# A change to a kernel

A Trainium2 kernel in raw Bass. Each change is traced through the code before it is run; then its result is given, and at the end why.

## The inputs

From the reference program:

~~~python
D_MODEL = 2048
BATCH = 1
SEQ = 512
DEPTH = 1
DEC_BATCH = 8
DEC_SEQ = 4
PAST_LEN = 2048
PAGE_SIZE = 128
MIX_WIDTH = D_MODEL
MLA_WIDTH = MIX_WIDTH // 2
CMLP_WIDTH = MIX_WIDTH - MLA_WIDTH
V_HEAD = 128
MLA_HEADS = MLA_WIDTH // V_HEAD
QK_NOPE = 128
QK_ROPE = 64
Q_RANK = 512
KV_RANK = 256
CHUNK = 128
CMLP_GW = 128
CMLP_GROUPS = CMLP_WIDTH // CMLP_GW
D_IN = Q_RANK + KV_RANK + QK_ROPE + 2 * CMLP_WIDTH
MEM_LEN = 256
MEM_HEADS = 4
MEM_HD = 128
MEM_INNER = MEM_HEADS * MEM_HD
D_FF = 4 * D_MODEL
Q_BLOCK = 128
ROPE_THETA = 10000.0
EPS = 1e-6
MLA_SCALE = (QK_NOPE + QK_ROPE) ** -0.5
kernel_name = 'hymba_mla_chunkmlp_decoder_step'
~~~

The reference program's inputs, by name, type and shape:

~~~text
x_prompt: float32 [1, 512, 2048]
x_sample: float32 [8, 4, 2048]
cache_kv_latent: float32 [1, 160, 128, 256]
cache_k_rope: float32 [1, 160, 128, 64]
cache_mem_k: float32 [1, 8, 256, 4, 128]
cache_mem_v: float32 [1, 8, 256, 4, 128]
page_table: int32 [8, 16]
mem_prompt: float32 [1, 256, 2048]
norm_mix_g: float32 [1, 2048]
w_in: float32 [1, 2048, 2880]
q_norm_g: float32 [1, 512]
w_q_up: float32 [1, 512, 1536]
kv_norm_g: float32 [1, 256]
w_uk: float32 [1, 256, 8, 128]
w_uv: float32 [1, 256, 8, 128]
v_norm_g: float32 [1, 1024]
w_spatial: float32 [1, 8, 128, 128]
b_spatial: float32 [1, 8, 128]
attn_out_g: float32 [1, 1024]
cmlp_out_g: float32 [1, 1024]
w_out: float32 [1, 2048, 2048]
norm_mem_g: float32 [1, 2048]
mem_in_g: float32 [1, 2048]
w_mem_q: float32 [1, 2048, 512]
w_mem_k: float32 [1, 2048, 512]
w_mem_v: float32 [1, 2048, 512]
w_mem_o: float32 [1, 512, 2048]
norm_ffn_g: float32 [1, 2048]
w_ffn_up: float32 [1, 2048, 8192]
w_ffn_down: float32 [1, 8192, 2048]
final_norm_g: float32 [2048]
~~~

## The kernel

This version passes the check below. Parts that the changes do not touch are left out, as marked.

~~~python
from contextlib import ExitStack
import concourse.bass as bass
from concourse import mybir
F32 = mybir.dt.float32
F32R = mybir.dt.float32r
I32 = mybir.dt.int32
ALU = mybir.AluOpType
ACT = mybir.ActivationFunctionType
AX = mybir.AxisListType.X
P = 128
D = 2048
KD = D // P
NP, NB, TS = 512, 8, 4
NS = NB * TS
TOK = NP + NS
HALF = TOK // 2
HEADS, ROPE, RT = 8, 64, 2
PAST, PAGE = 2048, 128
PAGES = PAST // PAGE
QUART = PAGES // 4
MEM, MH = 256, 4
MB = MEM // P
FFN_CHUNKS, CHUNK_TILES = 8, 8
EPS = 1e-6
MLA_SCALE = float((128 + ROPE) ** -0.5)
MEM_SCALE = float(128 ** -0.5)
PASSES = ((0, 0), (0, 1), (1, 0))
Z_Q, Z_KV, Z_PE, Z_V, Z_U, Z_TILES = 0, 4, 6, 7, 15, 23
U_IN, U_MEMK, U_MEMV = 0, 46, 54
U_QUP, U_KV, U_OUT, U_MEMQ, U_MEMO, U_FFN = 62, 68, 72, 104, 112, 120
UNITS = U_FFN + FFN_CHUNKS * 32
# ... lines 32 to 41 left out
GAINS = {}
# ... lines 43 to 48 left out
C_ID, C_ONE, C_COS, C_SIN = 0, 128, 256, 256 + TOK
C_CAUSAL = C_SIN + TOK
C_TRIL = C_CAUSAL + 128
C_BLOCK = C_TRIL + 128
C_NEW = C_BLOCK + NS
N_CONST = C_NEW + NB * NS
class Chain:
    def __init__(self, eng, sem):
        self.eng, self.sem, self.n, self.loop = eng, sem, 0, None
    def __call__(self, ins):
        ins.then_inc(self.sem, 1)
        self.n += 1
        self.eng.wait_ge(self.sem, self.n if self.loop is None else self.loop + self.n)
    def enter(self, i, per):
        self.base, self.per, self.n0 = self.n, per, self.n
        self.loop, self.n = i * per + self.base, 0
# ... lines 65 to 71 stand in the diff
        ARENA = 16512
        del arena
        at_end = [ARENA]
        def place(name, shape, dt, at):
            size = 4
            for s in shape[1:]:
                size *= s
            assert at % 32 == 0 and at + size <= 229344, (name, at, size)
            return nc.alloc_sbuf_tensor_at(name, shape, dt, offset=at)
        def fixed(name, shape, dt=F32):
            t = place(name, shape, dt, at_end[0])
            size = 4
            for s in shape[1:]:
                size *= s
            at_end[0] += (size + 31) // 32 * 32
            return t
        def sem(name):
            return ctx.enter_context(nc.semaphore(name))
        RAW = fixed("raw", [P, 4, 8, 128])
# ... lines 91 to 99 stand in the diff
        PES = fixed("k_rope_sample", [ROPE, NS])
        KNAT = fixed("latent_sample_rows", [NS, RT * 128])
        HM = fixed("head_max", [P, 4])
        HN = fixed("head_bias", [P, 4])
        HS = fixed("head_sum", [P, 4])
# ... lines 105 to 118 stand in the diff
        T = TOK * 4
        XG = place("xg", [P, 2, KD, TOK], F32R, TB)
        Z = place("z", [P, Z_TILES, TOK], F32, TB + 32 * T)
        X = place("x", [P, KD, TOK], F32, TB + 32 * T)
# ... lines 123 to 131 left out
        KVH = place("latent_split", [P, 2, RT, TOK], F32R, TB + 50176)
        PEH = place("k_rope_split", [P, 2, NP], F32R, TB + 58880)
        VT = place("v_rows", [P, 4, 1024], F32, TB)
        VTS = place("v_rows_sample", [NS, 1024], F32, TB + 16384)
        Q = place("q_heads", [P, 12, TOK], F32, TB + 60 * T)
# ... lines 137 to 143 stand in the diff
        VH = place("v_head_split", [P, 2, 4, 128], F32R, TB + 24576)
        NAT = place("page_rows", [P, PAGES, 256], F32, TB + 28672)
        PTH = []
        off = 45056
# ... lines 148 to 154 stand in the diff
        QM = place("mem_q", [P, MH, TOK], F32, TB + 48 * T)
        QMH = [place(f"mem_q_split{s}", [P, 2, NP], F32R, TB + 113152 + 4096 * s) for s in range(2)]
        PTM = place("mem_probs_t", [P, 2, MB, NP], F32R, TB + 121344)
        KMR = place("mem_k_raw", [P, MH, MEM], F32, TB + 129536)
# ... lines 159 to 161 left out
        CK = place("cache_k_sb", [P, NB, MH, MEM], F32, TB)
        CV = place("cache_v_sb", [P, NB, MB, 512], F32, TB + 32768)
# ... lines 164 to 167 left out
        PSUM = ctx.enter_context(nc.psum_tensor("psum", [P, 8, 512], F32))
        ident, ones = C[:, C_ID:C_ID + 128], C[:, C_ONE:C_ONE + 128]
        P_AT = (0, 128, 384, 768)
        ld_c, ld_g, ld_m, ld_sp, ld_uk, ld_uv, ld_x2, ld_mk, ld_ck, ld_pg = [
# ... lines 172 to 178 stand in the diff
        vch = sem("vector_steps")
        xg_hi, xg_lo = sem("split_hi"), sem("split_lo")
        sq, added, stat_sum, root, rstd = [sem(n) for n in "squared added squares_summed rooted rstd_ready".split()]
        eps_ok = sem("eps_ready")
        m_scaled, m_hi, m_lo = sem("mem_scaled"), sem("mem_hi"), sem("mem_lo")
        q_n, kv_n, pe_n, v_n = sem("q_normed"), sem("latent_normed"), sem("k_rope_ready"), sem("v_normed")
        gelu = sem("gelu_done")
        pj_hi, pj_lo = sem("proj_hi"), sem("proj_lo")
        tr, tr_out = sem("transposed"), sem("transposed_out")
# ... lines 188 to 200 stand in the diff
        msc, mnb, mex, mpn, mpt, mpth, mptl, mpv, mo = [
            sem(n) for n in ("mem_scored mem_bias_ready mem_exp mem_probs_ready mem_probs_t mem_probs_t_hi "
                             "mem_probs_t_lo mem_valued mem_head_out").split()]
        cs = sem("mem_sample_pe")
        cd = sem("mem_sample_dve")
        ca = sem("mem_sample_act")
        oh, olo = sem("mem_out_hi"), sem("mem_out_lo")
        fsq = sem("ffn_squared")
        ks_ok, half_used, sum_ok = sem("sample_latents_kept"), sem("unit_half_used"), sem("residual_squares_summed")
        h_lo = sem("ffn_hidden_lo")
# ... lines 211 to 249 stand in the diff
            sp.wait_ge(st_y, 64)
        @block.gpsimd
        def _(pool):
            pool.sem_inc(w_lo, 4)
            with pool.Fori(0, UNITS // 4) as i:
                for s in range(4):
                    pool.wait_ge(w_hi, i * 4 + (s + 1))
                    nc.gpsimd.tensor_tensor(HL[s % 2][:, 1, :, :], RAW[:, s, :, :], HL[s % 2][:, 0, :, :].bitcast(F32),
                                            ALU.subtract).then_inc(w_lo, 1)
# ... lines 259 to 264 stand in the diff
            act.dma_start(C[:, :], consts).then_inc(ld_c, 16)
            act.dma_start(MR[:, :, :], mem_t).then_inc(ld_m, 16)
            act.dma_start(PTAB[:, :], pages).then_inc(ld_pg, 16)
            act.dma_start(WT[:, :, :], w_sp_t).then_inc(ld_sp, 16)
            act.dma_start(W4[:, :, :], w_sp_4).then_inc(ld_sp, 16)
            act.dma_start(BS[:, :, :], b_sp).then_inc(ld_sp, 16)
            def hi(n):
                act.wait_ge(ld_w[n % 4], 16 * (n // 4 + 1))
                if n >= 2:
                    act.wait_ge(w_used, n - 1)
                nc.scalar.copy(HL[n % 2][:, 0, :, :], RAW[:, n % 4, :, :]).then_inc(w_hi, 1)
            def hi_loop(i, k, first, per=4):
                n = first + k
                act.wait_ge(ld_w[n % 4], (i * (per // 4) + (n // 4 + 1)) * 16)
                act.wait_ge(w_used, i * per + (n - 1))
                nc.scalar.copy(HL[n % 2][:, 0, :, :], RAW[:, n % 4, :, :]).then_inc(w_hi, 1)
            def square(name, k, src, w=TOK):
                if k == 0:
# ... lines 283 to 285 left out
                    nc.scalar.activation(ACC[:, 0:w], src, ACT.Square).then_inc(sq, 1)
# ... lines 287 to 291 left out
                nc.scalar.activation(TMP[k % 2][:, 0:w], src, ACT.Square).then_inc(sq, 1)
            def sqrt(name, dst, bank, width, w, free):
# ... lines 294 to 296 left out
                if w == TOK:
                    src = PSUM[:, bank:bank + 2, 0:HALF]
                    out = dst[:, :].rearrange("p (a n) -> p a n", a=2)
                else:
                    src, out = PSUM[:, bank, 0:w], dst[:, 0:w]
                nc.scalar.activation(out, src, ACT.Sqrt, bias=EPSC[:, 0:1], scale=1.0 / width).then_inc(root, 1)
            act.wait_ge(ld_g, 16)
            for k in range(KD):
                act.wait_ge(ld_x[k // 4], 16)
                nc.scalar.activation(XG[:, 0, k, :], X[:, k, :], ACT.Copy, scale=G[:, k:k + 1]).then_inc(xg_hi, 1)
# ... lines 307 to 358 left out
            def proj_hi(dst, src, ready, value):
                act.wait_ge(ready, value)
                nc.scalar.copy(dst, src).then_inc(pj_hi, 1)
# ... lines 362 to 369 left out
            act.dma_start(kv_t, Z[:, Z_KV:Z_KV + RT, :]).then_inc(st_out, 16)
            act.dma_start(pe_t, Z[0:ROPE, Z_PE, :]).then_inc(st_out, 16)
# ... lines 372 to 377 left out
            act.dma_start(WUK[:, :, :], w_uk_t).then_inc(ld_uk, 16)
# ... lines 379 to 393 left out
            sqrt("c", RX, 6, 1024, TOK, [(kv_n, 2)])
            for n in range(66, 72):
                hi(n)
            act.wait_ge(qabs_out, 2)
# ... lines 398 to 406 stand in the diff
                        last = nc.scalar.activation(PR[:, P_AT[qb]:P_AT[qb] + n], PSUM[:, qb, 0:n], ACT.Exp,
# ... lines 408 to 421 stand in the diff
                    act.wait_ge(pvs, NB + 1)
                nc.scalar.copy(XG[:, 0, k, :], Z[:, Z_U + k, :]).then_inc(a_hi, 1)
            act.wait_ge(uvs_out, 1)
            for k in range(8):
                square("a", k, Q[:, k, :])
            sqrt("a", RX, 6, 1024, TOK, [(c_n, 8)])
            hi(74)
            for k in range(8):
                act.wait_ge(a_n, k + 1)
                nc.scalar.copy(XG[:, 0, 8 + k, :], Q[:, k, :]).then_inc(a_hi, 1)
            act.wait_ge(a_lo, 16)
            act.dma_start(X[:, :, :], x_t).then_inc(ld_x2, 16)
# ... lines 434 to 442 left out
            def split_hi(name, first):
                for k in range(KD):
                    act.wait_ge(w_used, first)
                    act.wait_ge(t_out, {"x2": G_MEMQ, "x3": G_FFN}[name])
                    nc.scalar.activation(XG[:, 0, k, :], X[:, k, :], ACT.Copy,
                                         scale=G[:, GAINS[name] + k:GAINS[name] + k + 1]).then_inc(xg_hi, 1)
            split_hi("x2", U_MEMQ)
            act.wait_ge(ld_mk, 32)
            nc.scalar.copy(KMH[:, 0, :, :], KMR[:, :, :]).then_inc(kmh, 1)
            hi(106)
            nc.scalar.copy(VMH[:, 0, :, :], VMR[:, :, :]).then_inc(kmh, 1)
# ... lines 454 to 460 left out
            for h in range(MH):
# ... lines 462 to 464 left out
                nc.scalar.copy(QMH[h % 2][:, 0, :], QM[:, h, 0:NP]).then_inc(qmh, 1)
                act.wait_ge(mnb, h + 1)
                for qb in range(4):
                    last = nc.scalar.activation(PM[:, qb, :], PSUM[:, qb, 0:MEM], ACT.Exp, bias=HN[:, qb:qb + 1],
                                                scale=MEM_SCALE, accum_out=HS[:, qb:qb + 1])
                last.then_inc(mex, 1)
                for mb in range(MB):
                    act.wait_ge(mpt, 2 * h + mb + 1)
                    nc.scalar.copy(PTM[:, 0, mb, :], PSUM[:, 4 + mb, :]).then_inc(mpth, 1)
            act.wait_ge(cd, 3)
            nc.scalar.activation(PMS[:, 0:256], PMS[:, 0:256], ACT.Exp, scale=MEM_SCALE).then_inc(ca, 1)
            for k in range(MH):
                act.wait_ge(cd, 6)
                nc.scalar.copy(OMH[:, 0, k, :], QM[:, k, :]).then_inc(oh, 1)
# ... lines 479 to 507 left out
        def _(dve):
            step = Chain(dve, vch)
            tt, ts, stt = nc.vector.tensor_tensor, nc.vector.tensor_scalar, nc.vector.scalar_tensor_tensor
# ... lines 511 to 564 left out
            def rope(t):
# ... lines 566 to 653 left out
            for j in range(2, 12):
                q_out(j)
                if j == 5:
                    invert("c", RX)
                    for k in range(8):
                        g = GAINS["c"] + k
                        stt(Z[:, Z_U + k, :], Z[:, Z_U + k, :], G[:, g:g + 1], RX[:, :], ALU.mult, ALU.mult)\
                            .then_inc(c_n, 1)
            dve.wait_ge(t_out, G_QUP + 12)
            dve.wait_ge(st_out, 48)
            for h in range(4):
                dve.wait_ge(sc, h + 1)
                g = G_KV + h
                nc.vector.tensor_copy(KK[:, h, :], PSUM[:, 2 * (g % 2), :]).then_inc(t_out, 1)
            for j in range(2):
                rope(Q[:, 8 + j, :]).then_inc(q_ready, 1)
                dve.wait_ge(q_ready, j + 1)
            for kb in range(4):
                dve.wait_ge(sc, 5 + kb)
                g = G_KV + 4 + kb
                nc.vector.tensor_copy(VV[:, kb, 0:512], PSUM[:, 2 * (g % 2), :]).then_inc(t_out, 1)
            for j in range(2, 4):
                rope(Q[:, 8 + j, :]).then_inc(q_ready, 1)
                dve.wait_ge(q_ready, j + 1)
            for h in range(4, 8):
                dve.wait_ge(sc, 9 + h - 4)
                g = G_KV + 8 + h - 4
                nc.vector.tensor_copy(KK[:, h, :], PSUM[:, 2 * (g % 2), :]).then_inc(t_out, 1)
            for kb in range(4):
                dve.wait_ge(sc, 13 + kb)
# ... lines 684 to 690 left out
            for h in range(HEADS):
                src = Q[ROPE * (h % 2):ROPE * (h % 2) + ROPE, 8 + h // 2, NP:TOK].rearrange("p (b t) -> p b t", b=NB)
                last = nc.vector.tensor_copy(QRS[:, :, h, :], src)
            step(last)
            nc.vector.memset(PTH[3][:, 0, 0:128].bitcast(F32), 0.0)
            step(nc.vector.memset(PTH[3][:, 1, 0:128].bitcast(F32), 0.0))
            dve.wait_ge(qabs_out, 2)
            dve.wait_ge(t_out, G_KV + 16)
            def stage_qk(h, pair, hp, link):
                r = slice(ROPE * hp, ROPE * hp + ROPE)
# ... lines 701 to 781 stand in the diff
                tt(XG[:, 1, k, :], Z[:, Z_U + k, :], XG[:, 0, k, :].bitcast(F32), ALU.subtract).then_inc(a_lo, 1)
            dve.wait_ge(uvs, 1)
            nc.vector.tensor_copy(Q[:, 0:HEADS, NP:TOK], PSUM[:, 4, 0:HEADS * NS].rearrange("p (h s) -> p h s", h=HEADS))\
                .then_inc(uvs_out, 1)
            accumulate("a")
            invert("a", RX)
            for k in range(8):
                g = GAINS["a"] + k
                stt(Q[:, k, :], Q[:, k, :], G[:, g:g + 1], RX[:, :], ALU.mult, ALU.mult).then_inc(a_n, 1)
            for k in range(8):
                dve.wait_ge(a_hi, 9 + k)
                tt(XG[:, 1, 8 + k, :], Q[:, k, :], XG[:, 0, 8 + k, :].bitcast(F32), ALU.subtract).then_inc(a_lo, 1)
            def residual_loop(first_g, done, units_per_pair, trips, tiles=2):
                with dve.Fori(0, trips) as i:
                    step.enter(i, 2 * tiles)
                    for k in range(tiles):
# ... lines 798 to 801 left out
                        tt(x2, x2, banks(g), ALU.add).then_inc(t_out, 1)
# ... lines 803 to 812 left out
            dve.sem_inc(sum_ok, 1)
            split_lo("x2", 16)
            dve.wait_ge(kmh, 1)
            tt(KMH[:, 1, :, :], KMR[:, :, :], KMH[:, 0, :, :].bitcast(F32), ALU.subtract).then_inc(kml, 1)
            dve.wait_ge(kmh, 2)
            tt(VMH[:, 1, :, :], VMR[:, :, :], VMH[:, 0, :, :].bitcast(F32), ALU.subtract).then_inc(kml, 1)
            invert("x2", RX)
            for h in range(MH):
                g = G_MEMQ + h
                dve.wait_ge(w_used, U_MEMQ + 2 * h + 2)
                tt(two(QM[:, h, :]), banks(g), two(RX[:, :]), ALU.mult).then_inc(t_out, 1)
            for h in range(MH):
# ... lines 825 to 829 left out
                ts(HN[:, :], HM[:, :], -MEM_SCALE, None, ALU.mult).then_inc(mnb, 1)
# ... lines 831 to 846 left out
            ts(MDG[:, 0:128], ident, MQ[:, 0:1], None, ALU.mult).then_inc(cd, 1)
# ... lines 848 to 853 left out
            tt(MXM[:, 256:384], PMS[:, 0:128], PMS[:, 128:256], ALU.add).then_inc(cd, 1)
# ... lines 855 to 860 left out
            nc.vector.tensor_copy(QM[:, :, NP:TOK].rearrange("p h (b t) -> p h b t", b=NB),
                                  PSUM[:, 5, 0:128].rearrange("p (b h t) -> p h b t", b=NB, h=MH)).then_inc(cd, 1)
            for k in range(MH):
                dve.wait_ge(oh, k + 1)
                tt(OMH[:, 1, k, :], QM[:, k, :], OMH[:, 0, k, :].bitcast(F32), ALU.subtract).then_inc(olo, 1)
            step(nc.vector.memset(ACC[:, :], 0.0))
            residual_loop(G_MEMO, ((half_used, 7), (w_used, U_MEMO + 1)), 1, 8)
            dve.sem_inc(sum_ok, 1)
            split_lo("x3", 32)
            invert("x3", RX)
            with dve.Fori(0, FFN_CHUNKS) as c:
                with dve.Fori(0, CHUNK_TILES // 2) as p:
                    for t in range(2):
# ... lines 874 to 877 left out
                        stt(two(TMP[0][:, :]), banks(g), 0.0, two(RX[:, :]), ALU.max, ALU.mult).then_inc(t_out, 1)
# ... lines 879 to 881 left out
                        ts(hh, hs, 1.0, None, ALU.mult).then_inc(h_lo, 1)
                        dve.wait_ge(h_lo, j * 2 + 1)
                        tt(H[:, 1, bass.ds(p * 2 + t, 1), :], hs, hh.bitcast(F32), ALU.subtract).then_inc(h_lo, 1)
                with dve.Fori(0, 4) as p:
                    for t in range(4):
                        g = G_FFN + CHUNK_TILES + t
                        xs = X[:, bass.ds(p * 4 + t, 1), :].rearrange("p a (b n) -> p (a b) n", b=2)
                        dve.wait_ge(w_used, c * 32 + p * 4 + (U_FFN + 16 + t + 1))
                        tt(xs, xs, banks(g), ALU.add).then_inc(t_out, 1)
            accumulate("x4")
            invert("x4", RX)
            for k in range(KD):
                g = GAINS["x4"] + k
                stt(X[:, k, :], X[:, k, :], G[:, g:g + 1], RX[:, :], ALU.mult, ALU.mult).then_inc(y_ok, 1)
# ... lines 896 to 904 stand in the diff
                    for half in range(2):
                        last = mm(PSUM[:, s + half, 0:HALF], HL[slot][:, wp, blk, :],
                                  src[:, xp, k, HALF * half:HALF * (half + 1)],
                                  start=start and n == 0, stop=stop and n == 2)
                return last
            def wide_tile(g, n, i=None, per=0, tiles=0, ready=None):
# ... lines 911 to 914 left out
                for half in range(2):
                    pe.wait_ge(w_lo, n + half + 5 if i is None else i * per + (n + half + 5))
# ... lines 917 to 946 left out
            def mem_k(h):
                g = G_MEMK + h
                pe.wait_ge(t_out, g - 1)
                for half in range(2):
                    n = U_MEMK + 2 * h + half
                    pe.wait_ge(w_lo, n + 5)
# ... lines 953 to 1015 left out
            for j in range(12):
                g, n = G_QUP + j, U_QUP + j // 2
                pe.wait_ge(t_out, g - 1)
                if j % 2 == 0:
                    pe.wait_ge(w_lo, n + 5)
# ... lines 1021 to 1027 left out
            for group in range(2):
                n = U_KV + 2 * group
                pe.wait_ge(w_lo, n + 5)
                for h in range(4):
# ... lines 1032 to 1037 left out
                    last.then_inc(sc, 1)
                pe.wait_ge(sc, 8 * group + 4)
                pe.sem_inc(w_used, 1)
                pe.wait_ge(w_lo, n + 6)
                for kb in range(4):
                    g = G_KV + 8 * group + 4 + kb
                    pe.wait_ge(t_out, g - 1)
                    for k in range(RT):
                        for n3, (wp, xp) in enumerate(PASSES):
                            last = mm(PSUM[:, 2 * (g % 2), :], KVH[:, xp, k, 128 * kb:128 * kb + 128],
                                      HL[(n + 1) % 2][:, wp, 4 * k:4 * k + 4, :],
                                      start=k == 0 and n3 == 0, stop=k == RT - 1 and n3 == 2)
                    last.then_inc(sc, 1)
                pe.wait_ge(sc, 8 * group + 8)
                pe.sem_inc(w_used, 1)
            pe.wait_ge(ld_uk, 16)
            pe.wait_ge(t_out, G_KV)
            for r in range(RT):
                for h in range(HEADS):
                    last = mm(PSUM[:, 4 + r, NS * h:NS * h + NS], WUK[:, h, 128 * r:128 * r + 128], Q[:, h, NP:TOK],
                              start=True, stop=True)
# ... lines 1059 to 1114 stand in the diff
                        for n3, (vp, pp) in enumerate(PASSES):
# ... lines 1116 to 1125 stand in the diff
                for r in range(RT):
                    last = mm(PSUM[:, 4, NS * h:NS * h + NS], WUV[:, r, 128 * h:128 * h + 128], OL[:, r, h, :],
                              start=r == 0, stop=r == RT - 1)
            last.then_inc(uvs, 1)
            pe.wait_ge(h_out, HEADS + 1)
            sum_squares("a", 6)
            wide_tile(G_OUT, U_OUT, ready=(a_lo, 0))
            wide_tile(G_OUT + 1, U_OUT + 2)
# ... lines 1134 to 1178 left out
            nc.tensor.transpose(PSUM[:, 4, 0:128], MXM[:, 0:128], ident).then_inc(cs, 1)
            pe.wait_ge(cd, 2)
            mm(PSUM[:, 4, 128:256], ones, MDG[:, 0:128], start=True, stop=True).then_inc(cs, 1)
            pe.wait_ge(cd, 4)
            mm(PSUM[:, 4, 256:384], ones, MXM[:, 256:384], start=True, stop=True).then_inc(cs, 1)
# ... lines 1184 to 1228 left out
def kernel(x_prompt, x_sample, cache_kv_latent, cache_k_rope, cache_mem_k, cache_mem_v, page_table, mem_prompt,
# ... lines 1230 to 1265 left out
    w_stream = np.concatenate(stream, 0)
# ... lines 1267 to 1270 left out
    gains = np.concatenate([a(g).reshape(-1, P) for g in (norm_mix_g, q_norm_g, kv_norm_g, v_norm_g, attn_out_g,
                                                          cmlp_out_g, norm_mem_g, mem_in_g, norm_ffn_g,
                                                          final_norm_g)], 0).T
    consts = np.zeros((P, N_CONST), np.float32)
    consts[:, C_ID:C_ID + 128] = np.eye(P)
    consts[:, C_ONE:C_ONE + 128] = 1.0
    half = ROPE // 2
    pos = np.concatenate([np.arange(NP), np.tile(PAST + np.arange(TS), NB)]).astype(np.float32)
    inv = np.float32(10000.0) ** (-np.arange(half, dtype=np.float32) / np.float32(half))
    ang = pos[None, :] * inv.astype(np.float32)[:, None]
    cos, sin = np.cos(ang).astype(np.float32), np.sin(ang).astype(np.float32)
    consts[:, C_COS:C_COS + TOK] = np.concatenate([cos] * 4, 0)
    consts[:, C_SIN:C_SIN + TOK] = np.concatenate([-sin, sin, -sin, sin], 0)
    r = np.arange(P)
    consts[:, C_CAUSAL:C_CAUSAL + 128] = np.where(r[None, :] <= r[:, None], 0.0, -3e38)
# ... lines 1286 to 1295 stand in the diff
    wsp = a(w_spatial)[0]
    ins = {
        "w_stream": w_stream,
        "x_t": columns(x_all),
        "mem_t": columns(a(mem_prompt)[0]),
        "gains": gains,
        "consts": consts,
        "w_sp_t": wsp.transpose(2, 0, 1),
        "w_sp_4": np.tile(wsp[:, :TS, :TS].transpose(2, 0, 1), (NB, 1, NB)),
# ... lines 1305 to 1312 stand in the diff
        "mem_v_p": a(cache_mem_v)[0].reshape(NB, MB, P, MH * P).transpose(2, 0, 1, 3),
    }
    nc = bacc.Bacc("TRN2", target_bir_lowering=False, num_devices=1)
    arrays, args = {}, []
    for name, v in ins.items():
        v = np.ascontiguousarray(v)
        arrays[f"in_{name}"] = v
        args.append(nc.dram_tensor(f"in_{name}", v.shape, mybir.dt.from_np(v.dtype), kind="ExternalInput").ap())
    for i, shape in enumerate(_OUTS):
# ... lines 1322 to 1325 left out
    def rows(t):
# ... lines 1327 to 1334 left out
~~~

## The check

Each version is built for the chip and then run in the instruction-level simulator with its race detector on. The run must end, and the outputs must be finite and agree with the reference within bounds. A version can fail by a data race, a semaphore race, a deadlock, NaN or inf, wrong values, a read of memory that it has not written, or a refusal by the build. The simulator fills memory that was never written with NaN and refuses most reads of bytes that still belong to an earlier tile.

## Change 1, to the kernel above

~~~diff
--- before.py
+++ after.py
@@ -65,7 +65,7 @@
     def leave(self, trips):
         assert self.n == self.per, (self.n, self.per)
         self.loop, self.n = None, self.base + trips * self.per
-def trunk(nc, w_stream, x_t, mem_t, gains, consts, w_sp_t, w_sp_4, b_sp, w_uk_t, w_uv_p, pool_t, rope_t, pool_n,
+def trunk(nc, w_stream, x_t, mem_t, gains, consts, w_sp_t, w_sp_4, b_sp, w_uk_t, w_uv_p, pool_t, pool_n,
           pages, mem_k_t, mem_v_p, y_t, kv_t, pe_t, mk_t, mv_p, cv_t):
     with ExitStack() as ctx:
         arena = ctx.enter_context(nc.sbuf_tensor("arena", [P, 53200], F32))
@@ -91,9 +91,12 @@
         HL = [fixed(f"hl{s}", [P, 2, 8, 128], F32R) for s in range(2)]
         C = fixed("consts_sb", [P, N_CONST])
         G = fixed("gains_sb", [P, N_GAINS])
+        S_AT = at_end[0]
         RX = fixed("rstd_x", [P, TOK])
         TMP = [fixed(f"square{s}", [P, TOK]) for s in range(2)]
         ACC = fixed("square_sum", [P, TOK])
+        S = place("sample_scores", [NS, PAST + NS], F32, S_AT)
+        assert S_AT + (PAST + NS) * 4 <= at_end[0]
         QAS = fixed("q_abs_sample", [P, RT, NB, HEADS, TS])
         QRS = fixed("q_rope_sample", [ROPE, NB, HEADS, TS])
         KS = fixed("latent_sample", [P, RT, NS])
@@ -105,14 +108,13 @@
         HR = fixed("head_rsum", [P, 4])
         QA = fixed("q_abs_batch", [P, RT, NS])
         QR = fixed("q_rope_batch", [ROPE, NS])
-        MX = fixed("sample_max", [P, NS])
-        MQ = fixed("sample_max_col", [P, 1])
-        DG = fixed("sample_max_diag", [NS, NS])
-        MBC = fixed("sample_max_row", [P, NS])
-        SN = fixed("new_scores", [NS, NS])
-        PN = fixed("new_probs", [NS, NS])
-        SS = fixed("sample_sum", [P, NS])
-        RS = fixed("sample_rsum", [P, NS])
+        SMX = fixed("sample_quarter_max", [NS, 8])
+        SM = fixed("sample_max", [NS, 1])
+        SB = fixed("sample_bias", [NS, 1])
+        SS = fixed("sample_sum", [NS, 1])
+        SR = fixed("sample_rsum", [NS, 1])
+        PNT = fixed("new_probs_t", [NS, NS])
+        MQ = fixed("mem_sample_max_col", [P, 1])
         EPSC = fixed("eps", [P, 1])
         PTAB = fixed("page_ids", [1, NB * PAGES], I32)
         TB = at_end[0]
@@ -137,7 +139,8 @@
         KK = place("k_heads", [P, HEADS, NP], F32, TB + 63552)
         VV = place("v_heads", [P, 4, 1024], F32, TB + 79936)
         PR = place("probs", [P, 1280], F32, TB + 96320)
-        KT = place("page_cols", [P, 2, QUART, 384], F32, TB)
+        KT = [place(f"page_cols{q}", [P, QUART, 384], F32, at)
+              for q, at in enumerate((TB, TB + 6144, ARENA, ARENA + 6144))]
         QH = place("q_head_split", [P, 2, NP], F32R, TB + 12288)
         QRH = place("q_rope_head_split", [P, 2, NP], F32R, TB + 16384)
         KH = place("k_head_split", [P, 2, NP], F32R, TB + 20480)
@@ -148,7 +151,8 @@
         for kb, w in enumerate((512, 384, 256, 256)):
             PTH.append(place(f"probs_t{kb}", [P, 2, w], F32R, TB + off))
             off += 8 * w
-        PS = place("sample_probs", [P, PAGES, NS], F32, TB + 56320)
+        PST = place("sample_probs_t", [P, PAGES, NS], F32, TB + 56320)
+        SO = place("sample_latent_rows", [NS, RT * 128], F32, TB + 58368)
         WUK = place("w_uk_sb", [P, HEADS, 256], F32, TB + 55 * T)
         WUV = place("w_uv_sb", [P, RT, 1024], F32, TB + 55 * T)
         OL = place("latent_out_sample", [P, RT, HEADS, NS], F32, TB + 55 * T + 8192)
@@ -172,7 +176,7 @@
             sem(f"loaded_{n}") for n in "consts gains mem spatial w_uk w_uv x_again mem_kv mem_cache page_ids".split()]
         ld_x = [sem(f"loaded_x{c}") for c in range(4)]
         ld_w = [sem(f"loaded_unit_slot{s}") for s in range(4)]
-        ld_kt = [sem(f"loaded_page_cols{s}") for s in range(2)]
+        ld_kt = [sem(f"loaded_page_cols{q}") for q in range(4)]
         ld_nat = sem("loaded_page_rows")
         w_hi, w_lo, w_used = sem("unit_hi"), sem("unit_lo"), sem("unit_used")
         t_out = sem("tile_evacuated")
@@ -188,13 +192,14 @@
         mix, mix_out, mask_ok = sem("mixed"), sem("mixed_out"), sem("spatial_masked")
         q_ready, qabs, qabs_out = sem("q_ready"), sem("q_abs_done"), sem("q_abs_out")
         c_n = sem("c_normed")
-        stg, sc, nb, ex, pn = [sem(n) for n in
-                               "head_staged head_scored head_bias_ready head_exp head_probs_ready".split()]
+        stg_qk, stg_v, sc, nb, ex, pn = [
+            sem(n) for n in ("head_qk_staged head_v_staged head_scored head_bias_ready head_exp "
+                             "head_probs_ready").split()]
         pt, pt_hi, pt_lo, pv, h_out = [sem(n) for n in "probs_t probs_t_hi probs_t_lo head_valued head_out".split()]
-        qst, sn, kt_used, smx, mxt, dg, bc, ssub, sex, ssum, pvs, ol = [
-            sem(n) for n in ("sample_q_staged sample_scored page_cols_used sample_max_ready sample_max_t "
-                             "sample_diag sample_max_bc sample_shifted sample_exp sample_sum_ready sample_valued "
-                             "sample_out").split()]
+        qst, kt_used, s_max, s_out, sn, s_bias, sex, s_t, pst, pvs, s_rows, s_cols, ol = [
+            sem(n) for n in ("sample_q_staged quarter_scored quarter_max quarter_out new_keys_scored "
+                             "sample_bias_ready sample_exp sample_probs_transposed sample_probs_t_ready sample_valued "
+                             "sample_rows_ready sample_cols_done sample_out").split()]
         uvs, uvs_out = sem("sample_heads_done"), sem("sample_heads_out")
         a_n, a_hi, a_lo = sem("a_normed"), sem("merge_hi"), sem("merge_lo")
         kmh, kml, qmh, qml = sem("mem_kv_hi"), sem("mem_kv_lo"), sem("mem_q_hi"), sem("mem_q_lo")
@@ -211,39 +216,43 @@
         y_ok = sem("y_ready")
         st_out, st_y, st_mk = sem("stored_small"), sem("stored_y"), sem("stored_mem_kv")
         block = ctx.enter_context(nc.Block())
-        FIRST_UNITS = U_OUT + 4
         @block.sync
         def _(sp):
+            def load_unit(n, s, after):
+                sp.wait_ge(w_lo, after)
+                sp.dma_start(RAW[:, s, :, :], w_stream[bass.ds(n, 1), :, :, :].rearrange("a p b n -> (a p) b n"))\
+                    .then_inc(ld_w[s], 16)
             def load_units(first, n):
                 with sp.Fori(0, n // 4) as i:
                     for s in range(4):
-                        sp.wait_ge(w_lo, i * 4 + (first + s - 4 + 1 + 4))
-                        sp.dma_start(RAW[:, s, :, :], w_stream[bass.ds(i * 4 + (first + s), 1), :, :, :]
-                                     .rearrange("a p b n -> (a p) b n")).then_inc(ld_w[s], 16)
-            load_units(0, FIRST_UNITS)
+                        load_unit(i * 4 + (first + s), s, i * 4 + (first + s + 1))
+            load_units(0, U_OUT)
+            for s in range(2):
+                load_unit(U_OUT + s, s, U_OUT + s + 1)
             sp.wait_ge(ld_pg, 16)
             sp.wait_ge(w_used, U_KV)
+            sp.wait_ge(w_lo, U_OUT + 2 + 4)
             def page_ids(b, first):
                 return [sp.value_load(PTAB[0:1, bass.ds(b * PAGES + first + g, 1)], min_val=0,
                                       max_val=pool_n.shape[0] - 1) for g in range(QUART)]
             with sp.Fori(0, NB) as b:
                 for q in range(4):
-                    if q == 2:
-                        for first in range(0, PAGES, QUART):
-                            ids = page_ids(b, first)
-                            if first == 0:
-                                sp.wait_ge(pvs, b + 1)
-                            for g, pid in enumerate(ids):
-                                sp.dma_start(NAT[:, first + g, :], pool_n[bass.ds(pid, 1), :, :]
-                                             .rearrange("a p n -> (a p) n")).then_inc(ld_nat, 16)
                     ids = page_ids(b, q * QUART)
                     sp.wait_ge(kt_used, b * 4 + (q + 1))
                     for g, pid in enumerate(ids):
-                        sp.dma_start(KT[:, q % 2, g, 0:256], pool_t[bass.ds(pid, 1), :, :]
-                                     .rearrange("a p n -> (a p) n")).then_inc(ld_kt[q % 2], 16)
-                        sp.dma_start(KT[0:ROPE, q % 2, g, 256:384], rope_t[bass.ds(pid, 1), :, :]
-                                     .rearrange("a p n -> (a p) n")).then_inc(ld_kt[q % 2], 16)
-            load_units(FIRST_UNITS, UNITS - FIRST_UNITS)
+                        sp.dma_start(KT[q][:, g, :], pool_t[bass.ds(pid, 1), :, :].rearrange("a p n -> (a p) n"))\
+                            .then_inc(ld_kt[q], 16)
+                for first in range(0, PAGES, QUART):
+                    ids = page_ids(b, first)
+                    if first == 0:
+                        sp.wait_ge(pvs, b + 1)
+                    for g, pid in enumerate(ids):
+                        sp.dma_start(NAT[:, first + g, :], pool_n[bass.ds(pid, 1), :, :]
+                                     .rearrange("a p n -> (a p) n")).then_inc(ld_nat, 16)
+            sp.wait_ge(kt_used, 4 * NB + 4)
+            for s in range(2, 4):
+                load_unit(U_OUT + s, s, U_OUT + s + 1)
+            load_units(U_OUT + 4, UNITS - U_OUT - 4)
             for c in range(4):
                 sp.wait_ge(y_ok, 4 * c + 4)
                 sp.dma_start(y_t[:, 4 * c:4 * c + 4, :], X[:, 4 * c:4 * c + 4, :]).then_inc(st_y, 16)
@@ -259,6 +268,7 @@
         @block.scalar
         def _(act):
             act.sem_inc(fsq, 1)
+            act.sem_inc(pst, 1)
             act.dma_start(G[:, :], gains).then_inc(ld_g, 16)
             for c in range(4):
                 act.dma_start(X[:, 4 * c:4 * c + 4, :], x_t[:, 4 * c:4 * c + 4, :]).then_inc(ld_x[c], 16)
@@ -398,9 +408,14 @@
             act.dma_start(WUV[:, :, :], w_uv_p).then_inc(ld_uv, 16)
             hi(72)
             hi(73)
+            act.wait_ge(c_n, 8)
             with act.Fori(0, HEADS // 2) as i:
                 for hp in range(2):
                     h = i * 2 + hp
+                    def quarter_out(q):
+                        act.wait_ge(kt_used, h * 4 + (q + 5))
+                        nc.scalar.copy(S[:, 512 * q:512 * q + 512], PSUM[0:NS, 4 + q % 2, :]).then_inc(s_out, 1)
+                    quarter_out(0)
                     act.wait_ge(nb, h + 1)
                     for qb in range(4):
                         n = (qb + 1) * 128
@@ -408,14 +423,20 @@
                                                     bias=HN[:, qb:qb + 1], scale=MLA_SCALE,
                                                     accum_out=HS[:, qb:qb + 1])
                     last.then_inc(ex, 1)
+                    for q in range(1, 4):
+                        quarter_out(q)
+                    act.wait_ge(s_bias, h + 1)
+                    act.wait_ge(s_out, h * 4 + 4)
+                    nc.scalar.activation(S[:, :], S[:, :], ACT.Exp, bias=SB[:, :], scale=MLA_SCALE,
+                                         accum_out=SS[:, :]).then_inc(sex, 1)
                     for kb in range(4):
                         w = NP - 128 * kb
                         act.wait_ge(pt, h * 4 + (kb + 1))
                         lo = 0 if kb < 3 else 128
                         nc.scalar.copy(PTH[kb][:, 0, lo:lo + w], PSUM[:, kb, 128 * kb:NP]).then_inc(pt_hi, 1)
-                    act.wait_ge(ssub, h + 1)
-                    nc.scalar.activation(PS[:, :, :], PS[:, :, :], ACT.Exp, scale=MLA_SCALE).then_inc(sex, 1)
-                    nc.scalar.activation(PN[:, :], PN[:, :], ACT.Exp, scale=MLA_SCALE).then_inc(sex, 1)
+                    act.wait_ge(s_t, h + 1)
+                    nc.scalar.copy(PST[:, :, :], PSUM[:, 4, :].rearrange("p (g q) -> p g q", g=PAGES))
+                    nc.scalar.copy(PNT[:, :], PSUM[0:NS, 5, 0:NS]).then_inc(pst, 1)
             for k in range(8):
                 if k == 0:
                     act.wait_ge(c_n, 8)
@@ -701,81 +722,80 @@
                 sq_, sr = Q[:, bass.ds(h, 1), 0:NP], Q[r, bass.ds(pair + 8, 1), 0:NP]
                 sk = KK[:, bass.ds(h, 1), :]
                 for dst, src in ((QH[:, 0:1, :], sq_), (QRH[r, 0:1, :], sr), (KH[:, 0:1, :], sk)):
-                    link(ts(dst, src, 1.0, None, ALU.mult))
+                    last = ts(dst, src, 1.0, None, ALU.mult)
+                link(last)
                 for dst, hi_part, src in ((QH[:, 1:2, :], QH[:, 0:1, :], sq_), (QRH[r, 1:2, :], QRH[r, 0:1, :], sr),
                                           (KH[:, 1:2, :], KH[:, 0:1, :], sk)):
-                    link(tt(dst, src, hi_part.bitcast(F32), ALU.subtract))
+                    last = tt(dst, src, hi_part.bitcast(F32), ALU.subtract)
+                last.then_inc(stg_qk, 1)
             def stage_v(h, link):
                 src = VV[:, :, bass.ds(h * 128, 128)]
                 link(ts(VH[:, 0, :, :], src, 1.0, None, ALU.mult))
                 return tt(VH[:, 1, :, :], src, VH[:, 0, :, :].bitcast(F32), ALU.subtract)
+            def stage_sample(b):
+                ts(QA[:, :, :], QAS[:, :, bass.ds(b, 1), :, :].rearrange("p r a h t -> p r (a h t)"), 1.0, None,
+                   ALU.mult)
+                ts(QR[:, :], QRS[:, bass.ds(b, 1), :, :].rearrange("p a h t -> p (a h t)"), 1.0, None,
+                   ALU.mult).then_inc(qst, 1)
             stage_qk(0, 0, 0, step)
-            stage_v(0, step).then_inc(stg, 1)
+            stage_sample(0)
+            stage_v(0, step).then_inc(stg_v, 1)
             causal = C[:, C_CAUSAL:C_CAUSAL + 128]
-            def sample_out(b):
-                dve.wait_ge(pvs, b + 2)
-                step(nc.vector.reciprocal(RS[:, :], PSUM[:, 7, 0:NS]))
-                for r in range(RT):
-                    last = tt(OL[:, r, :, bass.ds(b * TS, TS)],
-                              PSUM[:, 7, 64 + 32 * r:96 + 32 * r].rearrange("p (h t) -> p h t", h=HEADS),
-                              RS[:, :].rearrange("p (h t) -> p h t", h=HEADS), ALU.mult)
-                last.then_inc(ol, 1)
-            PER = 44
+            PER = 18
             with dve.Fori(0, HEADS // 2) as i:
                 step.enter(i, PER)
                 for hp in range(2):
                     h = i * 2 + hp
-                    dve.wait_ge(sn, h + 1)
-                    ts(QA[:, :, :], QAS[:, :, bass.ds(h, 1), :, :].rearrange("p r a h t -> p r (a h t)"), 1.0, None,
-                       ALU.mult)
-                    ts(QR[:, :], QRS[:, bass.ds(h, 1), :, :].rearrange("p a h t -> p (a h t)"), 1.0, None,
-                       ALU.mult).then_inc(qst, 1)
+                    nxt, pair = (h + 1, i) if hp == 0 else ((h + 1) % HEADS, (i + 1) % (HEADS // 2))
+                    def quarter_max(q):
+                        dve.wait_ge(s_out, h * 4 + (q + 1))
+                        nc.vector.reduce_max(SMX[:, q:q + 1], S[:, 512 * q:512 * q + 512], AX).then_inc(s_max, 1)
                     dve.wait_ge(sc, h + 17)
                     for qb in range(4):
                         d = PSUM[:, qb, 128 * qb:128 * qb + 128]
-                        step(tt(d, d, causal, ALU.add))
+                        last = tt(d, d, causal, ALU.add)
+                    step(last)
                     for qb in range(4):
-                        step(nc.vector.reduce_max(HM[:, qb:qb + 1], PSUM[:, qb, 0:128 * (qb + 1)], AX))
+                        last = nc.vector.reduce_max(HM[:, qb:qb + 1], PSUM[:, qb, 0:128 * (qb + 1)], AX)
+                    step(last)
                     ts(HN[:, :], HM[:, :], -MLA_SCALE, None, ALU.mult).then_inc(nb, 1)
-                    nxt, pair = (h + 1, i) if hp == 0 else ((h + 1) % HEADS, (i + 1) % (HEADS // 2))
+                    quarter_max(0)
                     stage_qk(nxt, pair, 1 - hp, step)
-                    if hp == 1:
-                        sample_out(i * 2)
-                    dve.wait_ge(sn, h + 2)
-                    step(nc.vector.tensor_reduce(MX[:, :], PSUM[:, 4, :].rearrange("p (g q) -> p q g", g=PAGES), AX,
-                                                 ALU.max))
-                    step(tt(SN[:, :], PSUM[0:NS, 5, 0:NS],
-                            C[0:NS, bass.ds(h * NS + C_NEW, NS)], ALU.add))
-                    tt(MX[0:NS, :], MX[0:NS, :], SN[:, :], ALU.max).then_inc(smx, 1)
+                    quarter_max(1)
                     dve.wait_ge(ex, h + 1)
                     step(nc.vector.reciprocal(HR[:, :], HS[:, :]))
                     for qb in range(4):
                         p_ = PR[:, P_AT[qb]:P_AT[qb] + 128 * (qb + 1)]
                         last = ts(p_, p_, HR[:, qb:qb + 1], None, ALU.mult)
                     last.then_inc(pn, 1)
-                    dve.wait_ge(mxt, h + 1)
-                    step(nc.vector.reduce_max(MQ[0:NS, :], PSUM[0:NS, 5, 128:256], AX))
-                    ts(DG[:, :], C[0:NS, C_ID:C_ID + NS], MQ[0:NS, 0:1], None, ALU.mult).then_inc(dg, 1)
+                    quarter_max(2)
+                    quarter_max(3)
+                    dve.wait_ge(sn, h + 1)
+                    step(tt(S[:, PAST:PAST + NS], PSUM[0:NS, 7, 256:256 + NS], C[0:NS, bass.ds(h * NS + C_NEW, NS)],
+                            ALU.add))
+                    dve.wait_ge(s_max, h * 4 + 4)
+                    step(nc.vector.reduce_max(SMX[:, 4:5], S[:, PAST:PAST + NS], AX))
+                    step(nc.vector.reduce_max(SM[:, :], SMX[:, 0:5], AX))
+                    ts(SB[:, :], SM[:, :], -MLA_SCALE, None, ALU.mult).then_inc(s_bias, 1)
+                    stage_sample(nxt)
                     for kb in range(4):
                         dve.wait_ge(pt_hi, h * 4 + (kb + 1))
                         lo = 0 if kb < 3 else 128
                         w = NP - 128 * kb
                         tt(PTH[kb][:, 1, lo:lo + w], PSUM[:, kb, 128 * kb:NP],
                            PTH[kb][:, 0, lo:lo + w].bitcast(F32), ALU.subtract).then_inc(pt_lo, 1)
-                    dve.wait_ge(bc, h + 1)
-                    step(nc.vector.tensor_copy(MBC[:, :], PSUM[:, 5, 256:288]))
-                    dve.wait_ge(pvs, h + 1)
-                    tt(PS[:, :, :], PSUM[:, 4, :].rearrange("p (g q) -> p g q", g=PAGES),
-                       MBC[:, :].rearrange("p (a q) -> p a q", a=1).to_broadcast([P, PAGES, NS]), ALU.subtract)
-                    tt(PN[:, :], SN[:, :], MBC[0:NS, :], ALU.subtract).then_inc(ssub, 1)
                     dve.wait_ge(pv, h + 1)
                     ts(Q[:, bass.ds(h, 1), 0:NP], PSUM[:, 6:7, :], 1.0, None, ALU.mult).then_inc(h_out, 1)
-                    stage_v(nxt, step).then_inc(stg, 1)
-                    dve.wait_ge(sex, h * 2 + 2)
-                    step(nc.vector.tensor_reduce(SS[:, :], PS[:, :, :].rearrange("p g q -> p q g"), AX, ALU.add))
-                    tt(SS[0:NS, :], SS[0:NS, :], PN[:, :], ALU.add).then_inc(ssum, 1)
-                    if hp == 1:
-                        sample_out(i * 2 + 1)
+                    stage_v(nxt, step).then_inc(stg_v, 1)
+                    dve.wait_ge(pvs, h + 2)
+                    step(nc.vector.reciprocal(SR[:, :], SS[:, :]))
+                    ts(SO[:, :], PSUM[0:NS, 7, 0:256], SR[:, :], None, ALU.mult).then_inc(s_rows, 1)
+                    dve.wait_ge(s_cols, h + 1)
+                    for r in range(RT):
+                        last = ts(OL[:, r, :, bass.ds(h * TS, TS)],
+                                  PSUM[:, 7, 320 + 32 * r:352 + 32 * r].rearrange("p (h t) -> p h t", h=HEADS),
+                                  1.0, None, ALU.mult)
+                    last.then_inc(ol, 1)
                 step.leave(HEADS // 2)
             for k in range(8):
                 dve.wait_ge(a_hi, k + 1)
@@ -896,9 +916,8 @@
         @block.tensor
         def _(pe):
             mm = nc.tensor.matmul
-            pe.sem_inc(kt_used, 2)
+            pe.sem_inc(kt_used, 4)
             pe.sem_inc(pvs, 1)
-            pe.sem_inc(sn, 1)
             def tile_block(g, slot, blk, src, k, start, stop):
                 s = 2 * (g % 2)
                 for n, (wp, xp) in enumerate(PASSES):
@@ -1059,56 +1078,49 @@
                 last.then_inc(qabs, 1)
             pe.wait_ge(qabs_out, 2)
             pe.wait_ge(t_out, G_KV + 16)
-            def sample_values(b):
-                pe.wait_ge(sex, b * 2 + 2)
-                pe.wait_ge(ssum, b + 1)
-                pe.wait_ge(ol, b + 1)
-                mm(PSUM[:, 7, 0:NS], ones, SS[:, :], start=True, stop=True)
-                pe.wait_ge(ld_nat, (b + 1) * (16 * PAGES))
-                for r in range(RT):
-                    dst = PSUM[:, 7, 64 + 32 * r:96 + 32 * r]
-                    for g in range(PAGES):
-                        mm(dst, NAT[:, g, 128 * r:128 * r + 128], PS[:, g, :], start=g == 0, stop=False)
-                    last = mm(dst, KNAT[:, 128 * r:128 * r + 128], PN[:, :], start=False, stop=True)
-                last.then_inc(pvs, 1)
+            def head_scores(hp, h1):
+                rows = slice(ROPE * hp, ROPE * hp + ROPE)
+                pe.wait_ge(stg_qk, h1)
+                for qb in range(4):
+                    w = max(256, 128 * (qb + 1))
+                    for n3, (qp, kp) in enumerate(PASSES):
+                        mm(PSUM[:, qb, 0:w], QH[:, qp, 128 * qb:128 * qb + 128], KH[:, kp, 0:w], start=n3 == 0,
+                           stop=False)
+                    for n3, (qp, kp) in enumerate(PASSES):
+                        last = mm(PSUM[:, qb, 0:w], QRH[rows, qp, 128 * qb:128 * qb + 128], PEH[rows, kp, 0:w],
+                                  start=False, stop=n3 == 2)
+                last.then_inc(sc, 1)
+            head_scores(0, 1)
             with pe.Fori(0, HEADS // 2) as i:
                 for hp in range(2):
                     h = i * 2 + hp
-                    rows = slice(ROPE * hp, ROPE * hp + ROPE)
-                    pe.wait_ge(stg, h + 1)
-                    pe.wait_ge(pt_lo, h * 4 + 1)
-                    for qb in range(4):
-                        w = max(256, 128 * (qb + 1))
-                        for n3, (qp, kp) in enumerate(PASSES):
-                            mm(PSUM[:, qb, 0:w], QH[:, qp, 128 * qb:128 * qb + 128], KH[:, kp, 0:w], start=n3 == 0,
-                               stop=False)
-                        for n3, (qp, kp) in enumerate(PASSES):
-                            last = mm(PSUM[:, qb, 0:w], QRH[rows, qp, 128 * qb:128 * qb + 128], PEH[rows, kp, 0:w],
-                                      start=False, stop=n3 == 2)
-                    last.then_inc(sc, 1)
-                    if hp == 1:
-                        sample_values(i * 2)
                     pe.wait_ge(qst, h + 1)
+                    pe.wait_ge(pst, h + 1)
                     for q in range(4):
-                        pe.wait_ge(ld_kt[q % 2], (h * 2 + (q // 2 + 1)) * (2 * 16 * QUART))
-                        for g in range(QUART):
-                            dst = PSUM[:, 4, NS * (QUART * q + g):NS * (QUART * q + g) + NS]
-                            for r in range(RT):
-                                mm(dst, KT[:, q % 2, g, 128 * r:128 * r + 128], QA[:, r, :], start=r == 0, stop=False)
-                            last = mm(dst, KT[0:ROPE, q % 2, g, 256:384], QR[:, :], start=False, stop=True)
-                        last.then_inc(kt_used, 1)
+                        pe.wait_ge(ld_kt[q], (h + 1) * (16 * QUART))
+                        if q >= 2:
+                            pe.wait_ge(s_out, h * 4 + (q - 1))
+                        dst = PSUM[0:NS, 4 + q % 2, :]
+                        for r in range(RT):
+                            mm(dst, QA[:, r, :], KT[q][:, :, 128 * r:128 * r + 128], start=r == 0, stop=False)
+                        mm(dst, QR[:, :], KT[q][0:ROPE, :, 256:384], start=False, stop=True).then_inc(kt_used, 1)
+                    pe.wait_ge(ol, h + 1)
                     for r in range(RT):
-                        mm(PSUM[0:NS, 5, 0:NS], KS[:, r, :], QA[:, r, :], start=r == 0, stop=False)
-                    mm(PSUM[0:NS, 5, 0:NS], PES[:, :], QR[:, :], start=False, stop=True).then_inc(sn, 1)
+                        mm(PSUM[0:NS, 7, 256:256 + NS], QA[:, r, :], KS[:, r, :], start=r == 0, stop=False)
+                    mm(PSUM[0:NS, 7, 256:256 + NS], QR[:, :], PES[:, :], start=False, stop=True).then_inc(sn, 1)
                     pe.wait_ge(pn, h + 1)
                     for kb in range(4):
                         for qb in range(kb, 4):
                             last = nc.tensor.transpose(PSUM[:, kb, 128 * qb:128 * qb + 128],
                                                        PR[:, P_AT[qb] + 128 * kb:P_AT[qb] + 128 * kb + 128], ident)
                         last.then_inc(pt, 1)
-                    pe.wait_ge(smx, h + 1)
-                    nc.tensor.transpose(PSUM[0:NS, 5, 128:256], MX[:, :], ident).then_inc(mxt, 1)
+                    pe.wait_ge(sex, h + 1)
+                    for g in range(PAGES):
+                        nc.tensor.transpose(PSUM[:, 4, NS * g:NS * g + NS], S[:, 128 * g:128 * g + 128],
+                                            ident[0:NS, 0:NS])
+                    nc.tensor.transpose(PSUM[0:NS, 5, 0:NS], S[:, PAST:PAST + NS], ident[0:NS, 0:NS]).then_inc(s_t, 1)
                     pe.wait_ge(h_out, h + 1)
+                    pe.wait_ge(stg_v, h + 1)
                     for kb in range(4):
                         pe.wait_ge(pt_lo, h * 4 + (kb + 2))
                         q0 = min(128 * kb, 256)
@@ -1116,10 +1128,17 @@
                             last = mm(PSUM[:, 6, q0:NP], VH[:, vp, kb, :], PTH[kb][:, pp, :],
                                       start=kb == 0 and n3 == 0, stop=kb == 3 and n3 == 2)
                     last.then_inc(pv, 1)
-                    pe.wait_ge(dg, h + 1)
-                    mm(PSUM[:, 5, 256:288], ones[0:NS, :], DG[:, :], start=True, stop=True).then_inc(bc, 1)
-                    if hp == 1:
-                        sample_values(i * 2 + 1)
+                    pe.wait_ge(pst, h + 2)
+                    pe.wait_ge(ld_nat, (h + 1) * (16 * PAGES))
+                    for g in range(PAGES):
+                        mm(PSUM[0:NS, 7, 0:256], PST[:, g, :], NAT[:, g, :], start=g == 0, stop=False)
+                    mm(PSUM[0:NS, 7, 0:256], PNT[:, :], KNAT[:, :], start=False, stop=True).then_inc(pvs, 1)
+                    head_scores(1 - hp, h + 2)
+                    pe.wait_ge(s_rows, h + 1)
+                    for r in range(RT):
+                        last = nc.tensor.transpose(PSUM[:, 7, 320 + 32 * r:352 + 32 * r],
+                                                   SO[:, 128 * r:128 * r + 128], ident[0:NS, 0:NS])
+                    last.then_inc(s_cols, 1)
             pe.wait_ge(ld_uv, 16)
             pe.wait_ge(ol, NB + 1)
             for h in range(HEADS):
@@ -1286,10 +1305,10 @@
     consts[:, C_TRIL:C_TRIL + 128] = r[:, None] <= r[None, :]
     s = np.arange(NS)
     consts[:NS, C_BLOCK:C_BLOCK + NS] = (s[:, None] // TS == s[None, :] // TS) & (s[:, None] % TS <= s[None, :] % TS)
-    new = np.full((NS, NB, HEADS, TS), -3e38, np.float32)
+    new = np.full((HEADS, TS, NB, NS), -3e38, np.float32)
     for b in range(NB):
         for k in range(TS):
-            new[b * TS + k, b, :, k:] = 0.0
+            new[:, k:, b, b * TS + k] = 0.0
     consts[:NS, C_NEW:C_NEW + NB * NS] = new.reshape(NS, -1)
     lat, rope = a(cache_kv_latent)[0], a(cache_k_rope)[0]
     n_pool = lat.shape[0]
@@ -1305,8 +1324,8 @@
         "b_sp": np.broadcast_to(a(b_spatial)[0][None], (P, 8, P)),
         "w_uk_t": uk.transpose(2, 1, 0),
         "w_uv_p": uv.reshape(RT, P, HEADS * P).transpose(1, 0, 2),
-        "pool_t": lat.reshape(n_pool, PAGE, RT, P).transpose(0, 3, 2, 1).reshape(n_pool, P, RT * PAGE),
-        "rope_t": rope.transpose(0, 2, 1),
+        "pool_t": np.concatenate([lat.reshape(n_pool, PAGE, RT, P).transpose(0, 3, 2, 1).reshape(n_pool, P, -1),
+                                  np.concatenate([rope.transpose(0, 2, 1)] * 2, 1)], 2),
         "pool_n": lat,
         "pages": a(page_table).astype(np.int32).reshape(1, -1),
         "mem_k_t": a(cache_mem_k)[0].transpose(3, 0, 2, 1),
~~~

### Trace

1. Hunks in order:
 - Signature: `rope_t` is dropped.
 - `S` [32,2080] is laid over `RX`, `TMP`, `ACC`.
 - `MX`, `DG`, `MBC`, `SN`, `PN`, `RS` go; `SMX`, `SM`, `SB`, `SR`, `PNT` arrive, and `SS` and `MQ` are redeclared.
 - `KT` becomes four buffers, two at `TB` and two over `RAW`.
 - `PS` becomes `PST` at `TB + 56320`; `SO` is new at `TB + 58368`.
 - Semaphores: `ld_kt` ×4, `stg_qk`, `stg_v`, `s_max`, `s_out`, `s_bias`, `s_t`, `pst`, `s_rows`, `s_cols`.
 - sync: unit and page loading order.
 - scalar: quarter copies from banks 4/5, one Exp over `S`, copies to `PST`/`PNT`.
 - vector: staging, quarter maxima, bias, `SO`, `OL`; `PER` is 18.
 - tensor: `head_scores` (banks 0-3), quarter scores (4/5), new keys and values (7), transposes.
 - host: `C_NEW` layout, and `pool_t` with 384 columns.

2. Size of `S`: 2080*4 = 8320 bytes. `RX`, two `TMP` and `ACC` take 4*2176 = 8704, so the assert holds. `RX` was last read by the eight `c_n` operations, and scalar has `act.wait_ge(c_n, 8)`. The body of `rope` is left out. If it uses `TMP`, its results are waited through `q_ready` before `qst`, and the first `S` write waits on `kt_used` 5, which follows `qst`. After the loop, `square("a")` follows `uvs_out`, past every use of `S`.

3. Can `KT[2]`, `KT[3]` overwrite live units? Each is 4*384*4 = 6144 bytes, so together they cover RAW bytes 0..12288, which are slots 0, 1 and 2. sync waits `w_lo` at 78. From an initial 4, this means 74 units, 0 to 73, were subtracted. `hi(72)` and `hi(73)` come before the scalar loop and need `w_used` 71 and 72, which the four KV units supply. Units 74 and 75 load after `kt_used` 36 = 4 + 32, when all quarters are consumed. Unit 74 is the 19th load of slot 2, and `hi(74)` wants 16*19. The last stretch is 376 - 76 = 300 units, 75 trips. These overlays are closed.

4. `KT[0]` and `KT[1]` end at TB+12288, where `QH` begins. Reload of quarter q for b waits `kt_used` b*4+q+1: for b=1, q=0 that is 5, reached when quarter 0 of b=0 was read. `ld_kt[q]` gains 64 per batch and the wait is (h+1)*64. `NAT` for b waits `pvs` b+1, and its count is (h+1)*256.

5. Progress for h=0: tensor finds `qst` 1, `pst` 1 and runs q=0, 1. Scalar's `quarter_out(0)` raises `s_out` to 1, which admits q=2. Scalar then needs `nb` 1, which vector issues before `quarter_max(0)`. After `ex`, scalar copies quarters 1 to 3. Vector reaches `pn`, then `sn`, then `s_bias`. Scalar's Exp gives `sex`, tensor gives `s_t`, and scalar's `pt_hi` copies precede its `s_t` wait, so neither blocks the other. `stg_v` 1 comes from the prologue. `pv`, `stage_v`, `pst` 2, `pvs` 2, `s_rows`, `s_cols` and `ol` follow. The last trip asks `head_scores` for `stg_qk` 9, and the prologue plus eight stagings give 9. No cycle appears.

6. `PER`: per head the steps are causal, maxima, one in `stage_qk`, `HR`, new scores, `SMX`, `SM`, `stage_v`, `SR`, which is 9; twice is 18. The assert holds.

7. PSUM: banks 4/5 for the next head wait `pst`, which follows both scalar copies. Banks 0-3 for the next head are written after `pt_lo` h*4+5, the last vector read. Bank 7 new scores wait `ol` h+1. Its values wait `sex`, which follows vector's read of the new scores. Its transposes wait `s_rows`. Each quarter output is 4*128 = 512 columns, one bank. No bank collision shows here.

8. Is `QA` overwritten early? `stage_sample(nxt)` follows vector's `sn` h+1, the last matmul reading `QA`/`QR`. Rows of `S` run (h,t), and host `new[:, k:, b, b*TS+k]` reshaped to 32 rows matches them.

9. Does the new placement of `PST` and `SO` touch anything live? `PST` takes 16*32*4 = 2048 bytes, TB+56320..58368. `KVH` takes 2*2*544*4 = 8704 bytes, TB+50176..58880, and its last printed reader is the V projection, before `t_out` `G_KV + 16`. `SO` is [32,256] fp32, 1024 bytes, TB+58368..59392. `PEH` is placed at TB+58880 and takes 4096 bytes. So `SO[:, 128:256]` shares TB+58880..59392, partitions 0-31, with `PEH[0:32, 0, 0:128]`. The old `PS` ended at 58368 and did not reach it.

10. Is `PEH` still live? `head_scores` reads `PEH[rows, kp, 0:w]` for every head, with rows 0-63 for even heads. Nothing in the printed loop rewrites it. At h=0 tensor raises `pvs` to 2 and starts `head_scores(1, 2)` on rows 64-127, which are disjoint partitions from `SO`. Vector writes `SO` after `dve.wait_ge(pvs, h + 2)`. Tensor waits `s_rows` 1 afterwards, so head 2's scores later read latent values in place of rotary keys 0-127 in partitions 0-31.

11. At h=1 tensor raises `pvs` to 3 and then issues `head_scores(0, 3)`, reading `PEH[0:64, ...]`. Its only wait is `stg_qk` 3, which vector raised much earlier in the trip. Vector, after `pvs` 3 and a reciprocal, writes `SO` with `ts(SO[:, :], ...)`. Does a later wait order them? Vector's `dve.wait_ge(s_cols, h + 1)` stands after the write, and tensor's `s_rows` wait stands after the reads. `sc` 19 is awaited only in the next trip. Tensor reads and vector writes of the same bytes are therefore unordered. The engines run in parallel and are ordered only through semaphores, as the Trainium skill says in "Trainium Architecture — The Big Picture". The same pair recurs at h=3, 5 and 7.

12. Weighing: waits, counts and the other overlays hold. The overlap of `SO` with `PEH` gives an unordered write against matmul reads from h=1 on, whatever the timing. It also gives finite but wrong prompt scores for even heads from head 2, visible only when outputs are compared. With the race detector on, the data race should be reported first, and wrong values are the runner-up.

Verdict before the run: it fails with a data race (chance of passing: 3 in 100).

### Result

The version read memory that it had not written, or went out of bounds.

~~~text
RuntimeError: Attempt to read data for sbuf tensor k_rope_split_92 (id: 50) accessed memory that's potentially conflicting with
  - sample_latent_rows_113 (line 80, 
~~~

## Trying a fix

Steps 9 to 11 found this: `k_rope_split` is `PEH`, `sample_latent_rows` is `SO`; the message is cut after that. `SO` must leave `PEH`; `PST` is dead between `pvs` and `s_cols`. The same slip: `XG` reuses `QH` and `QRH` during the ninth `head_scores`, so scalar must await `sc` 25.

~~~diff
--- before.py
+++ after.py
@@ -153,5 +153,5 @@
             off += 8 * w
         PST = place("sample_probs_t", [P, PAGES, NS], F32, TB + 56320)
-        SO = place("sample_latent_rows", [NS, RT * 128], F32, TB + 58368)
+        SO = place("sample_latent_rows", [NS, RT * 128], F32, TB + 56320)
         WUK = place("w_uk_sb", [P, HEADS, 256], F32, TB + 55 * T)
         WUV = place("w_uv_sb", [P, RT, 1024], F32, TB + 55 * T)
@@ -442,4 +442,5 @@
                     act.wait_ge(c_n, 8)
                     act.wait_ge(pvs, NB + 1)
+                    act.wait_ge(sc, HEADS + 17)
                 nc.scalar.copy(XG[:, 0, k, :], Z[:, Z_U + k, :]).then_inc(a_hi, 1)
             act.wait_ge(uvs_out, 1)
~~~

`SO` is written after `pvs` ends the reads of `PST`; scalar refills `PST` after the next `s_t`, which tensor raises past its `ol` wait. Both tiles are rewritten whole for each head. `sc` reaches 16 + 1 + 8 = 25 without scalar's post-loop work. The main risks are the alternating ownership of shared bytes and clashes in left-out code; the printed order favours a pass. Chance of passing: 84 in 100.

The patched version passed the check.

The run confirms that the overlap is gone once `SO` takes the dead bytes of `PST`; the patched version was not run on a chip. Moving `SO` cures the reported fault, and the existing waits order its uses and those of `PST`. That tensor's first `ol` wait passes rests on `ol` starting at 1, which is inferred from `pe.wait_ge(ol, NB + 1)` after eight increments, since the line that would raise it first is left out. The `act.wait_ge(sc, HEADS + 17)` line closes a second gap in the printed order, but no run tested it alone, so its need is not proven by a run. That gap is not the same slip as the placement of `SO`: `XG` reused those bytes before the change too, and the fault is a wait that no longer covers the moved reads.

## Why change 1 failed

The check's own rule decides: it refuses most reads of bytes that now hold another tile's data, the read of `PEH` among them. That head 2's scores made the refused read is likely, since the message gives neither instruction nor trip.

Before the change, the loop placed no row tile beside the split keys. Each head's scores also came before its values, so `pvs` 9 followed the last use of `QH`. With scores issued after `pvs`, that count no longer covers them: a wait covers only what is ordered before its increments.

A chip would be harmed by the overlap, by the code's own order: from head 2 on, even heads would score against latent values in place of part of the rotary keys (not run).

The trace in hindsight. Steps 9 and 10 found the exact bytes and the exact later read. Step 12 misranked them. It called the ordered overwrite "finite but wrong prompt scores", "visible only when outputs are compared", without applying the printed rule that most such reads are refused. Step 10 had `s_rows` 1 ordering the h=0 write before head 2's reads, so that the bytes belong to `SO` by then does not depend on the schedule. The race in step 11 is real, but it concerns the h=1 write, which comes after those bytes had already changed owner. The patched version does not have it, since `SO` no longer touches `PEH`.

The overlay walk also missed a later race. At h=7 tensor raises `pvs` to 9 and only then issues `head_scores(0, 9)`, while scalar needed only `act.wait_ge(pvs, NB + 1)` before writing `XG[:, 0, k, :]`, whose first eight tiles cover TB to TB+17408. Nothing printed in the failing version orders the two, and no run reported this race. Step 12's weighing that the other overlays hold was therefore too broad. The patched version adds the missing wait on `sc`.

To carry over. When a change places a new buffer by hand, compare its whole byte range with that of every buffer whose data is still to be read, in this trip or a later one. If an ordered write lands on live bytes, rank the checker's refusal of the next read above a possible race or a final comparison. When a change moves reads past a semaphore's increment, recheck every wait that relied on that count.
